# A change to a kernel

A Trainium2 kernel in Tile for eight cores. Each change is traced through the code before it is run; then its result is given, and at the end why.

## The inputs

From the reference program:

~~~python
D_MODEL = 1024
BATCH = 1
SEQ = 512
DEPTH = 2
GRID_W = 64
CTX_LEN = 256
N_BRANCH = 4
BRANCH_W = D_MODEL // 2
CONV_W = 3
MLSTM_HEADS = 4
MLSTM_HD = BRANCH_W // MLSTM_HEADS
MLSTM_CHUNK = 64
POOL_WINDOWS = (2, 4, 8, 16)
POOL_GW = BRANCH_W // len(POOL_WINDOWS)
ATT_HEAD_DIM = 64
ATT_Q_HEADS = BRANCH_W // ATT_HEAD_DIM
ATT_KV_HEADS = 2
ATT_WINDOW = 128
ATT_BLOCK = 128
ROPE_BASE = 10000.0
SC_W = BRANCH_W
D_FF = 2816
EPS = 1e-6
SPLITS = (BRANCH_W, BRANCH_W, BRANCH_W, BRANCH_W, 4 * MLSTM_HEADS,
          BRANCH_W,
          ATT_Q_HEADS * ATT_HEAD_DIM, ATT_KV_HEADS * ATT_HEAD_DIM, ATT_KV_HEADS * ATT_HEAD_DIM,
          SC_W, SC_W, SC_W,
          N_BRANCH * D_MODEL)
IN_WIDTH = sum(SPLITS)
kernel_name = 'hybrid_mlstm_pool_swa_conv_diffusion_block'
_drawn_inputs = setup_float32
def setup_float32(seed: int = 0) -> dict:
    key = jax.random.key(0)
    ks = jax.random.split(key, 20)
    D = D_MODEL
    nrm = lambda k, shape, s: jax.random.normal(k, shape, jnp.float32) * s
    x = nrm(ks[0], (BATCH, SEQ, D), 1.0)
    c = nrm(ks[1], (BATCH, D), 1.0)
    ctx = nrm(ks[2], (BATCH, CTX_LEN, D), 1.0)
    c_ctx = nrm(ks[3], (D,), 1.0)
    w_mod = nrm(ks[4], (DEPTH, D, 6 * D), 0.5 * D ** -0.5)
    b_mod = nrm(ks[5], (DEPTH, 6 * D), 0.01)
    norm_g = 1.0 + nrm(ks[6], (DEPTH, 4, D), 0.05)
    w_in = nrm(ks[7], (DEPTH, D, IN_WIDTH), D ** -0.5)
    mlstm_qk_conv = nrm(ks[8], (DEPTH, CONV_W, 2 * BRANCH_W), CONV_W ** -0.5)
    in_bias = nrm(ks[9], (DEPTH, 2, MLSTM_HEADS), 0.1)
    f_bias = jnp.linspace(3.0, 6.0, MLSTM_HEADS)[None, None] + nrm(ks[10], (DEPTH, 2, MLSTM_HEADS), 0.1)
    mlstm_gate_bias = jnp.concatenate([in_bias, f_bias], axis=1)
    pool_w = nrm(ks[11], (DEPTH, len(POOL_WINDOWS), POOL_GW, POOL_GW), POOL_GW ** -0.5)
    pool_scale = 1.0 + nrm(ks[12], (DEPTH, BRANCH_W), 0.05)
    attn_sink = nrm(ks[13], (DEPTH, ATT_Q_HEADS), 0.5)
    sconv_w = nrm(ks[14], (DEPTH, CONV_W, SC_W), CONV_W ** -0.5)
    w_branch = nrm(ks[15], (DEPTH, N_BRANCH, BRANCH_W, D), BRANCH_W ** -0.5)
    w_out = nrm(ks[16], (DEPTH, D, D), D ** -0.5)
    ffn_up = nrm(ks[17], (DEPTH, D, 2 * D_FF), D ** -0.5)
    ffn_conv = nrm(ks[18], (DEPTH, CONV_W, 2 * D_FF), CONV_W ** -0.5)
    ffn_down = nrm(ks[19], (DEPTH, D_FF, D), D_FF ** -0.5)
    return {'x': x, 'c': c, 'ctx': ctx, 'c_ctx': c_ctx, 'w_mod': w_mod, 'b_mod': b_mod, 'norm_g': norm_g,
            'w_in': w_in, 'mlstm_qk_conv': mlstm_qk_conv, 'mlstm_gate_bias': mlstm_gate_bias,
            'pool_w': pool_w, 'pool_scale': pool_scale, 'attn_sink': attn_sink, 'sconv_w': sconv_w,
            'w_branch': w_branch, 'w_out': w_out, 'ffn_up': ffn_up, 'ffn_conv': ffn_conv, 'ffn_down': ffn_down}
def setup_float32(seed=0):
    import zlib
    import numpy as np
    out = dict(_drawn_inputs(seed))
    spreads = {}
    factors = {}
    for name, (base, spread) in spreads.items():
        noise = np.random.default_rng([zlib.crc32(name.encode()), seed]).standard_normal(out[name].shape)
        drawn = base * np.exp(spread * noise) if base else spread * noise
        out[name] = jnp.asarray(drawn.astype(out[name].dtype))
    for name, factor in factors.items():
        out[name] = (out[name] * factor).astype(out[name].dtype)
    return out
def setup_inputs():
    return {k: jnp.asarray(v).astype(jnp.bfloat16) for k, v in setup_float32(0).items()}
~~~

## The kernel

This version passes the check below. Parts that the changes do not touch are left out, as marked.

~~~python
import numpy as np
import ml_dtypes
from concourse import bass, mybir
BF = mybir.dt.bfloat16
F32 = mybir.dt.float32
AF = mybir.ActivationFunctionType
OP = mybir.AluOpType
AX = mybir.AxisListType
GROUPS = [list(range(8))]
NEG = -1.0e30
EPS = 1e-6
SHARD8 = ("core_a", "core_b", "hbm")
def input_shard_spec():
    return {
        "x": (None, SHARD8, None),
        "ctx": (None, SHARD8, None),
    }
def _tables():
    bf = ml_dtypes.bfloat16
    i = np.arange(128)
    ident = np.eye(128, dtype=np.float32)
    perm = np.zeros((128, 128), np.float32)
# ... lines 23 to 40 left out
    for g, w in enumerate((2, 4, 8, 16)):
        hf = w // 2
        def band(sblk, tblk, nblk):
            T = nblk * 128
            s = sblk * 128 + i[:, None]
            tt = tblk * 128 + i[None, :]
            lo = np.clip(tt - hf, 0, T)
            hi = np.clip(tt + hf, 0, T)
            return np.where((s >= lo) & (s < hi), 1.0 / (hi - lo), 0.0) - (s == tt)
# ... lines 50 to 55 left out
def kernel(tc, ins, outs):
# ... lines 57 to 61 left out
    with tc.sbuf_pool(name="wp", bufs=1) as wp, \
# ... lines 63 to 68 left out
        V, S, G, PE = nc.vector, nc.scalar, nc.gpsimd, nc.tensor
        def after(load, gate):
            tc.add_manual_dep(load.ins, gate.ins.name, mybir.DependencyInfo(mybir.DependencyClass.Sync, mybir.DependencyReason.DATA), reason="pace")
            return load
        def gated(load, gate):
            return load if gate is None else after(load, gate)
        def mark():
            return len(nc.cur_bb.bb.instructions)
        def pin(start, eng):
            ins_ = [i for i in nc.cur_bb.bb.instructions[start:] if i.engine == eng]
            for a, b in zip(ins_, ins_[1:]):
                tc.add_manual_dep(b, a.name, mybir.DependencyInfo(mybir.DependencyClass.NoSync, mybir.DependencyReason.DATA), reason="order")
        def mm(out, lhsT, rhs, start, stop):
            return PE.matmul(out, lhsT=lhsT, rhs=rhs, start=start, stop=stop)
        def big():
            return pmm.tile([128, 1024], F32, tag="mm", name="mm")
        def small():
            return psm.tile([128, 512], F32, tag="sm", name="smp")
        ps = nc.sync.partition_id()
        pg = nc.gpsimd.partition_id()
        def wtile(j):
            return wp.tile([128, 1024], BF, tag="W%d" % j, name="W%d" % j)
        def mod_src(l, c0, n):
            return ins["w_mod"][l].rearrange("(k p) f -> p k f", p=128)[:, :, bass.ds(c0, n)]
        def load_mod_early(l, tiles, gate=None):
            ws = []
            for j, t_ in enumerate(tiles):
                w = wtile(t_)
                wv = w[:].rearrange("p (k f) -> p k f", k=4)
                gated(nc.sync.dma_start(out=wv, in_=mod_src(l, ps * 256, 256)[:, 4 * j:4 * j + 4, :]), gate)
                ws += [wv[:, k, :] for k in range(4)]
            return ws
        def load_mod_late(l, gate):
            src = mod_src(l, ps * 512 + 2048, 512)
            ws = []
            for k in range(8):
                w = modl[k][:, 512 * l:512 * l + 512]
                gated(nc.sync.dma_start(out=w, in_=src[:, k, :]), gate)
                ws.append(w)
            return ws
        def load_in(l, gates=None, only=None):
            gates = gates or {}
            src = ins["w_in"][l].rearrange("(k p) f -> p k f", p=128)
            W = {}
            def piece(name, width, parts, early=0):
                w = wp.tile([128, 8, width], BF, tag="w_" + name, name="w_" + name)
                for j, (o, n, c) in enumerate(parts):
                    gate = gates.get(name) if j >= early else None
                    ld = nc.sync.dma_start(out=w[:, :, o:o + n], in_=src[:, :, bass.ds(c, n)])
                    if gate is not None:
                        after(ld, gate)
                W[name] = w
            h, d = ps // 2, ps % 2
            if only is None or "tm" in only:
              piece("tm", 258, [(0, 128, h * 128 + 1024), (128, 1, d * 4 + h + 2048),
                                (129, 64, (ps // 4) * 64 + 3216), (193, 1, d * 4 + h + 2056),
                              (194, 64, ps * 64 + 2064)], 2 if l == 0 else 0)
            if only is None or "q" in only:
              piece("q", 128, [(0, 128, h * 128)])
            if only is None or "k" in only:
              piece("k", 128, [(0, 128, h * 128 + 512)])
            if only is None or "aqk" in only:
              piece("aqk", 128, [(0, 64, ps * 64 + 2576), (64, 64, (ps // 4) * 64 + 3088)])
            if only is None or "pp" in only:
              piece("pp", 128, [(0, 64, ps * 64 + 3856), (64, 64, ps * 64 + 4368)])
            if only is None or "op" in only:
              piece("op", 128, [(0, 64, ps * 64 + 1536), (64, 64, ps * 64 + 3344)])
            if only is not None and "g" not in only:
                return W
            w = wp.tile([128, 8, 512], BF, tag="w_g", name="w_g")
            for i in BR_ORDER:
                ld = nc.sync.dma_start(out=w[:, :, i * 128:i * 128 + 128], in_=src[:, :, bass.ds(ps * 128 + 4880 + i * 1024, 128)])
                if gates.get("g") is not None:
                    after(ld, gates["g"])
            W["g"] = w
            return W
        def load_mix(l, gate, free=(), order=None):
            wb = {}
            srcb = ins["w_branch"][l].rearrange("n (k p) f -> p (n k) f", p=128)
            srco = ins["w_out"][l].rearrange("(k p) f -> p k f", p=128)
            order = order or DN_ORDER
            for j in order:
                w = wtile(j)
                gated(nc.sync.dma_start(out=w[:], in_=srcb[:, j, :] if j < 16 else srco[:, j - 16, :]), None if j in free else gate)
                wb[j] = w
            return {"br": [wb[j] for j in range(16)], "o": [wb[j] for j in range(16, 24)]}
        BR_ORDER = [3, 1, 2, 0]
        DN_ORDER = [12, 13, 14, 15, 4, 5, 6, 7, 8, 9, 10, 11, 0, 1, 2, 3] + list(range(16, 24))
        def load_up(l, gate):
            wu = wp.tile([128, 8, 704], BF, tag="w_up", name="w_up")
            srcu = ins["ffn_up"][l].rearrange("(k p) f -> p k f", p=128)
            for i in range(2):
                gated(nc.sync.dma_start(out=wu[:, :, 352 * i:352 * i + 352], in_=srcu[:, :, bass.ds(ps * 352 + 2816 * i, 352)]), gate)
            return wu
        def load_dn(l, wd, pieces, gate):
            srcd = ins["ffn_down"][l].rearrange("(r f) e -> r f e", r=8)
            for (i, r) in pieces:
                P = 96 if i == 2 else 128
                w = wtile(24 + r if i == 0 else DN_ORDER[i * 8 - 8 + r])
                after(nc.sync.dma_start(out=w[0:P, :], in_=srcd[r, i * 128:i * 128 + P, :]), gate)
                wd[i, r] = w
        rowsA = cp.tile([128, 128], BF, name="rowsA")
        rowsB = cp.tile([128, 128], BF, name="rowsB")
        V.memset(rowsA[:], 0.0)
        cst = cp.tile([128, 1536], BF, name="cst")
# ... lines 174 to 180 left out
        maskE = cp.tile([128, 896], BF, name="maskE")
# ... lines 182 to 184 left out
        prow = cp.tile([1, 8], BF, name="prow")
# ... lines 186 to 192 left out
        identf = cp.tile([128, 128], F32, name="identf")
        V.tensor_copy(identf[:], ident)
        onesb = cp.tile([128, 128], BF, name="onesb")
        V.memset(onesb[:], 1.0)
        epst = cp.tile([128, 1], F32, name="epst")
        V.memset(epst[:], EPS)
        meanb = cp.tile([128, 128], BF, name="meanb")
        V.memset(meanb[:], 1.0 / 1024)
        onec = cp.tile([128, 1], F32, name="onec")
        V.memset(onec[:], 1.0)
        prmA = cp.tile([128, 128], F32, name="prmA")
        prmB = cp.tile([128, 128], F32, name="prmB")
        def flip(rows, prm):
            pt = psm.tile([128, 128], BF, tag="sm", name="ptr")
            PE.transpose(pt[:], rows[:], ident)
            V.tensor_copy(prm[:], pt[:])
        flip(rowsB, prmB)
        normg = prmB[:, 16:80].rearrange("p (l i k) -> p l i k", l=2, i=4)
        def qkc(l, t, a):
            c = 64 + l * 6 + t * 2 + a
            return prmA[:, c:c + 1]
        def fcv(l, t, g, i):
            c = 76 + 12 * i + l * 6 + t * 2 + g
            return prmA[:, c:c + 1]
        def scv(l, t):
            c = 112 + l * 3 + t
            return prmA[64:128, c:c + 1]
        def pscale(l):
            return prmA[:, 118 + l:119 + l]
        bmod = [prmB[:, 80:128], prmA[:, 0:48]]
        pbc = cp.tile([128, 8], F32, name="pbc")
        sink8 = cp.tile([128, 2], F32, name="sink8")
        maskM = cp.tile([128, 896], BF, name="maskM")
        band = cp.tile([128, 5, 128], BF, name="band")
        wpool = cp.tile([64, 2, 128], BF, name="wpool")
        tri = cp.tile([128, 896], BF, name="tri")
        cth = cp.tile([128, 16], F32, name="cth")
        S.activation(cth[:], prmB[:, 0:16], AF.Tanh, scale=0.5)
        dmy = cp.tile([128, 1], F32, name="dmy")
        def preload(func, src):
            if func == AF.Copy:
                return S.copy(dmy[:], src)
            return S.activation(dmy[:], src, func, scale=0.0, bias=epst[:])
        preload(AF.Abs_reciprocal_sqrt, cth[:, 0:1])
        cs1 = cp.tile([128, 16], F32, name="cs1")
        V.scalar_tensor_tensor(cs1[:], cth[:], 1.0, prmB[:, 0:16], OP.add, OP.mult)
        scol = cp.tile([128, 8, 2], BF, name="scol")
# ... lines 240 to 255 left out
        def late_setup(gate):
            gated(nc.sync.dma_start(out=maskM[:], in_=masks_d[bass.ds(1 - ps % 2, 1), :, :].squeeze(0)), gate)
            gated(nc.sync.dma_start(out=cst[:, 128:1536], in_=consts_d[:, 128:1536]), gate)
            gated(nc.sync.dma_start(out=band[:], in_=bands_d[bass.ds(ps // 2, 1), :, :, :].squeeze(0)), gate)
            gated(nc.sync.dma_start(out=wpool[:], in_=ins["pool_w"].rearrange("l g c d -> (g c) l d")[bass.ds(ps * 64, 64), :, :]), gate)
            flip(rowsA, prmA)
            pb = small()
            mm(pb[:, 0:8], onesb[0:1, :], prow[:], True, True)
            V.tensor_copy(pbc[:], pb[:, 0:8])
            for l in range(2):
                V.tensor_scalar(sink8[:, l:l + 1], pbc[:, 4 * l + 2:4 * l + 3], 8.0, None, OP.mult)
        def win(tab, blk, c0, w):
            o = 384 - blk * 128 + c0
            return tab[:, o:o + w]
        def bcast(out, in_, pattern, which):
            kw = {"repeat": pattern} if which == "ag" else {"rearrange": pattern}
            return out, in_, kw
        def exchange(items):
            with tc.collective(replica_groups=GROUPS, shared_outs=[o for o, _, _ in items], sems=len(items)) as cc:
                sems = cc.sems
                incs = []
                for (o, i_, kw), sem in zip(items, sems):
                    incs.append(cc.remote_dma_broadcast_einops(o, i_, remote_sem=sem, **kw))
                for (o, i_, kw), sem, inc in zip(items, sems, incs):
                    cc.wait_inc(sem, inc, acquire=[o])
        def mod_mm(parts, tag):
# ... lines 282 to 290 left out
            loc = cp.tile([128, 2 * nch], F32, tag="modloc" + tag, name="modloc")
            g_ = V.tensor_copy(loc[:], pm[:, 0:2 * nch])
            alls = cp.tile([128, 8, 2 * nch], F32, tag="modall" + tag, name="modall")
            return alls, loc, g_
        def mod_item(alls, loc):
            return bcast(alls[:], loc[:], "R p f -> S p R f", "ag")
        mods = [cp.tile([128, 6, 8, 2], F32, name="modsm%d" % l) for l in range(2)]
        def gb(l, i):
            return normg[:, l, i, :].unsqueeze(2).to_broadcast([128, 8, 2])
        def badd(l, alls, o, a, n, gate):
            md = cp.tile([128, 8, n, 2], F32, tag="mod%d" % n, name="mod")
            b_ = bmod[l][:, a:a + 8 * n].rearrange("p (r i) -> p r i", i=n).unsqueeze(3).to_broadcast([128, 8, n, 2])
            gated(V.tensor_tensor(md[:], alls[:, :, o:o + 2 * n].rearrange("p r (i w) -> p r i w", w=2), b_, OP.add), gate)
            return md[:].rearrange("p r i w -> p (r i) w")
        def mod_early(l, alls, o, gate=None):
            md = badd(l, alls, o, 0, 2, gate)
            g_ = V.scalar_tensor_tensor(mods[l][:, 0], md[:, 8:16, :], 1.0, gb(l, 0), OP.add, OP.mult)
            V.tensor_copy(mods[l][:, 1], md[:, 0:8, :])
            return g_
        def mod_late(l, alls, o, gate=None):
            md = badd(l, alls, o, 16, 4, gate)
            V.tensor_tensor(mods[l][:, 2], md[:, 0:8, :], gb(l, 1), OP.mult)
            V.scalar_tensor_tensor(mods[l][:, 3], md[:, 16:24, :], 1.0, gb(l, 2), OP.add, OP.mult)
            V.tensor_copy(mods[l][:, 4], md[:, 8:16, :])
            V.tensor_tensor(mods[l][:, 5], md[:, 24:32, :], gb(l, 3), OP.mult)
        def mcol(l, j, which, sl, w):
            return mods[l][:, j, sl, which:which + 1].to_broadcast([128, sl.stop - sl.start, w])
        xrX = cp.tile([128, 8, 64], F32, name="xrX")
        xrC = cp.tile([128, 8, 32], F32, name="xrC")
        def rstd_of(sq, w, c):
            st = small()
            for k in range(8):
                mm(st[:, 0:w], meanb[:], sq[:, k, :], k == 0, k == 7)
            rs = t2.tile([128, w], BF, tag="rs%d" % c, bufs=1, name="rs")
            S.activation(rs[:], st[:, 0:w], AF.Abs_reciprocal_sqrt, bias=epst[:])
            return rs
        def bc8(rs, w):
            return rs[:].unsqueeze(1).to_broadcast([128, 8, w])
        def halves(w):
            return [slice(0, 4), slice(4, 8)] if w > 32 else [slice(0, 8)]
        def send_u(u, w, c):
            uT = apool.tile([128, 8, 8, w], BF, tag="uTc" if c else "uTx", name="uT")
            exchange([bcast(uT[:], u[:], "R p k t -> S p k R t", "ag")])
            return uT
        def res_stream(c, src, hs, xr, l, j, which, w, between=None):
            sq = apool.tile([128, 8, w], BF, tag="sqc" if c else "qk0", name="sq")
            mg = apool.tile([128, 8, w], BF, tag="cmg" if c else "nmb", name="mg")
            al = slice(0, 8)
            S.activation(sq[:], src, AF.Square, scale=hs)
            V.scalar_tensor_tensor(mg[:], src, hs, mcol(l, j, which, al, w), OP.mult, OP.mult)
            rs = rstd_of(sq, w, c)
            if between is not None:
                between()
            V.tensor_tensor(mg[:], mg[:], bc8(rs, w), OP.mult)
            return mg
        def u_stream(c, mg, xr, l, j, which, w, func, between=None):
            sq = apool.tile([128, 8, w], BF, tag="sqc" if c else "qk0", name="sq")
            for sl in halves(w):
                V.tensor_tensor(xr[:, sl, :], xr[:, sl, :], mg[:, sl, :], OP.add)
                S.activation(sq[:, sl, :], xr[:, sl, :], AF.Square)
            xa = apool.tile([128, 8, w], BF, tag="cmg" if c else "nmb", name="xa")
            V.tensor_tensor(xa[:], xr, mcol(l, j, which, slice(0, 8), w), OP.mult)
            rs = rstd_of(sq, w, c)
            if between is not None:
                between()
            ub = apool.tile([128, 8, w], BF, tag="cub" if c else "qk1", name="ub")
            V.tensor_tensor(ub[:], xa[:], bc8(rs, w), OP.mult)
            u = apool.tile([128, 8, w], BF, tag="Pc" if c else "Pac", name="u")
            gate = V.tensor_tensor(u[:], ub[:], mcol(l, j + 1, which, slice(0, 8), w), OP.add)
            uT = send_u(u, w, c)
            if func is not None:
                gate = preload(func, u[:, 0, 0:1])
            return uT, gate
        ysA = cp.tile([128, 8, 3, 96], BF, name="ysA")
        V.memset(ysA[64:128, :, 2, :], 0.0)
        ysH = cp.tile([128, 8, 96], BF, name="ysH")
        ka = cp.tile([65, 768], BF, name="ka")
        V.memset(ka[64:65, :], 1.0)
        qa = cp.tile([65, 768], BF, name="qa")
        def rx(ap512):
            return ap512.rearrange("p (r t) -> p r t", r=8)
        def conv3(y, src, l_taps, p0, p1, ctx):
            w0, w2 = l_taps
            V.scalar_tensor_tensor(y[p0:p1, 1:512], src[:, 0:511], w0, y[p0:p1, 1:512], OP.mult, OP.add)
            V.scalar_tensor_tensor(y[p0:p1, 0:511], src[:, 1:512], w2, y[p0:p1, 0:511], OP.mult, OP.add)
            if ctx:
                V.scalar_tensor_tensor(y[p0:p1, 513:768], src[:, 512:767], w0, y[p0:p1, 513:768], OP.mult, OP.add)
                V.scalar_tensor_tensor(y[p0:p1, 512:767], src[:, 513:768], w2, y[p0:p1, 512:767], OP.mult, OP.add)
        def layer(l, first_u, hooks):
# ... lines 380 to 383 left out
            NT = 768 if full else 512
            nblk = 6 if full else 4
            uTx, uTc, gate = first_u
            W, WR = hooks["u"](gate)
            def gemm(pt, w, c0, M, ctx, ks=range(8)):
                if ctx and last:
                    for k in ks:
                        mm(rx(pt[0:M, 512:768]), w[:, k, c0:c0 + M], uTc[:, k], k == 0, k == 7)
                for k in ks:
                    mm(rx(pt[0:M, 0:512]), w[:, k, c0:c0 + M], uTx[:, k], k == 0, k == 7)
                    if ctx and not last:
                        mm(rx(pt[0:M, 512:768]), w[:, k, c0:c0 + M], uTc[:, k], k == 0, k == 7)
            def c6(tag, dt=F32, shape=(128, 6)):
                return sm.tile(list(shape), dt, tag=tag, name=tag)
            tm = apool.tile([128, 6, 258], BF, tag="tm", name="tm")
            gts = sm.tile([128, 6, 2], F32, tag="gts", name="gts")
# ... lines 400 to 422 left out
            def conv_in(nm, a):
                ctx = full or a == 1
                N = 768 if ctx else 512
                pt = big()
                gemm(pt, W[nm], 0, 128, ctx)
                return pt, N, ctx
            def conv_mid(a, st):
                pt, N, ctx = st
                y = t2.tile([128, 768], F32, tag="cy", name="cy")
                S.activation(y[:, 0:N], pt[:, 0:N], AF.Identity, scale=qkc(l, 1, a))
                conv3(y, pt, (qkc(l, 0, a), qkc(l, 2, a)), 0, 128, ctx)
                th = t2.tile([128, 768], BF, tag="cth2", name="cth2")
                S.activation(th[:, 0:N], y[:, 0:N], AF.Tanh, scale=0.5)
                return y, th, N
            def conv_end(a, st):
                y, th, N = st
                o = apool.tile([128, 768], BF, tag="qk%d" % a, name="qkm")
                V.scalar_tensor_tensor(o[:, 0:N], th[:, 0:N], 1.0, y[:, 0:N], OP.add, OP.mult)
                return o
# ... lines 442 to 464 left out
            qkr = apool.tile([128, 768], BF, tag="qkr", name="qkr")
# ... lines 466 to 468 left out
            def gcol(b):
                return (pgx, b) if b < 4 else (pgc, b - 4)
# ... lines 471 to 473 left out
            with tc.high_priority():
                M = c6("M")
                cmax = sm.tile([128, 1], F32, tag="cmax", name="cmax")
                cm0 = sm.tile([128, 1], F32, tag="cm0", name="cm0")
                V.tensor_reduce(cm0[:], pgc[:, 0:256], AX.X, OP.max)
                V.tensor_scalar(cmax[:], cm0[:], 0.0, None, OP.max)
                junk = t2.tile([128, 512], BF, tag="ra", bufs=1, name="junk")
# ... lines 481 to 494 left out
            ra = t2.tile([128, 512], BF, tag="ra", bufs=1, name="ra")
            V.tensor_tensor(ra[:], qkr[:, 0:512], cosT, OP.mult)
            rb = t2.tile([128, 512], BF, tag="rb", bufs=1, name="rb")
# ... lines 498 to 503 left out
            p11 = t2.tile([128, 768], BF, tag="cth2", name="p11")
            S.copy(p11[0:64, 0:NT], ptp[64:128, 0:NT])
            prd = apool.tile([128, 768], BF, tag="prd", name="prd")
# ... lines 507 to 514 left out
            nmb = apool.tile([128, 768], F32, tag="nmb", name="nmb")
# ... lines 516 to 518 left out
            yc = t2.tile([128, 768], F32, tag="cy", name="yc")
# ... lines 520 to 539 left out
            plT = t2.tile([64, 768], BF, tag="cth2", name="plT")
            S.copy(plT[:, 0:NT], ppl[0:64, 0:NT])
            gsend = apool.tile([128, 4, 8, 96], BF, tag="gsend", name="gsend")
            grec = [apool.tile([128, 8, n], BF, tag="grec%d" % i, name="grec") for i in range(4)]
            def gate_chunks(which):
                for i in which:
                    pt = big()
                    for c in range(4):
                        gemm(pt, W["g"], i * 128, 128, full, range(2 * c, 2 * c + 2))
                        if c < 3:
                            yield
                    S.activation(gsend[:, i, :, 0:64], rx(pt[:, 0:512]), AF.Tanh, scale=0.5)
                    if full:
                        S.activation(gsend[:, i, :, 64:96], rx(pt[:, 512:768]), AF.Tanh, scale=0.5)
                    yield
            def gate_send(which, more=()):
                exchange([bcast(grec[i][:], gsend[:, i, :, 0:n], "R p S t -> S p R t", "a2a") for i in which] + list(more))
            chunks = gate_chunks(BR_ORDER[:2])
            def fill(k=1):
                for _ in range(k):
                    if next(chunks, 0) == 0:
                        return
# ... lines 562 to 589 left out
            nmx = sm.tile([128, 6], BF, tag="nmx", name="nmx")
# ... lines 591 to 594 left out
            Pm = apool.tile([128, 6, 512], BF, tag="Pm", name="Pm")
            Pc = apool.tile([128, 2, 256], BF, tag="Pc", name="Pc")
            Pa = apool.tile([128, 6, 512], BF, tag="Pa", name="Pa")
            Pac = apool.tile([128, 2, 256], BF, tag="Pac", name="Pac")
            CS = 128.0 ** -0.5 / 4
# ... lines 600 to 603 left out
            def p_exp(blk):
                dst, s0, sb, q0, N, mask = blk
                e = t2.tile([128, 512], BF, tag="e", name="e")
                nonlocal ge
                if mask is not None:
                    ag = t2.tile([128, 768], F32, tag="cy", name="arg")
                    (G if sb % 2 == 0 else V).tensor_tensor(ag[:, 0:N], nmb[:, q0:q0 + N], mask, OP.add)
                    ge = S.activation(e[:, 0:N], ag[:, 0:N], AF.Exp, bias=g[:, sb:sb + 1])
                else:
                    S.activation(e[:, 0:N], nmb[:, q0:q0 + N], AF.Exp, bias=g[:, sb:sb + 1])
                return e
            def p_mul(blk, e):
                dst, s0, sb, q0, N, mask = blk
                sp = small()
                mm(sp[:, 0:N], kT[:, s0:s0 + 128], qT[:, q0:q0 + N], True, True)
                V.scalar_tensor_tensor(dst, sp[:, 0:N], CS, e[:, 0:N], OP.mult, OP.mult)
            def st_local(kb):
                lo, hi = max(0, kb - 1), min(3, kb + 1)
                wd = (hi - lo + 1) * 128
                sp = small()
                mm(sp[:, 0:wd], ka[:, kb * 128:(kb + 1) * 128], qa[:, lo * 128:(hi + 1) * 128], True, False)
                if kb > 0:
                    mm(sp[:, 0:128], ident, mU, False, kb == 3)
                if kb < 3:
                    mm(sp[:, wd - 128:wd], ident, mL, False, True)
                S.activation(Pa[:, kb, lo * 128:(hi + 1) * 128], sp[:, 0:wd], AF.Exp, scale=0.125)
            def st_ctx(cb, own):
                sp = small()
                if own:
                    mm(sp[:, 0:256], ka[:, 512 + cb * 128:640 + cb * 128], qa[:, 512:768], True, True)
                    S.activation(Pac[:, cb, :], sp[:, 0:256], AF.Exp, scale=0.125)
                else:
                    mm(sp[:], ka[:, 512 + cb * 128:640 + cb * 128], qa[:, 0:512], True, True)
                    S.activation(Pa[:, 4 + cb, :], sp[:], AF.Exp, scale=0.125)
# ... lines 638 to 663 left out
            ytm = apool.tile([128, 6, 192], BF, tag="ytm", name="ytm")
            po = small()
            pov = po[:, 0:nblk * 65].rearrange("p (b c) -> p b c", c=65)
            for nb in range(nblk):
# ... lines 668 to 671 left out
                else:
                    for cb in range(2):
                        mm(pov[:, nb, :], Pac[:, cb, (nb - 4) * 128:(nb - 3) * 128], tm[:, 4 + cb, 129:194], cb == 0, cb == 1)
            dna = c6("dna")
            V.tensor_tensor(dna[:, 0:nblk], pov[:, :, 64], esk[:, 0:nblk], OP.add)
# ... lines 677 to 679 left out
            hb = nblk // 2
            ph = big()
            phv = ph[:].rearrange("p (b f) -> p b f", b=2)[:, :, 0:hb * 129].rearrange("p b (i c) -> p b i c", c=129)
            for tb in range(nblk):
                ov = phv[:, tb // hb, tb % hb, :]
                if tb < 4:
                    for sb in range(6):
                        mm(ov, Pm[:, sb, tb * 128:(tb + 1) * 128], tm[:, sb, 0:129], sb == 0, sb == 5)
                else:
                    for cb in range(2):
                        mm(ov, Pc[:, cb, (tb - 4) * 128:(tb - 3) * 128], tm[:, 4 + cb, 0:129], cb == 0, cb == 1)
            pat = psm.tile([128, 768], BF, tag="sm", name="pat")
            for b in range(nblk):
                PE.transpose(pat[0:64, b * 128:(b + 1) * 128], ytm[:, b, 128:192], ident)
            S.copy(ysA[0:64, :, 1, 0:64], rx(pat[0:64, 0:512]))
            if full:
                S.copy(ysA[0:64, :, 1, 64:96], rx(pat[0:64, 512:768]))
            den = phv[:, :, :, 128]
            def v6(t):
                return t[:, 0:nblk].rearrange("p (b i) -> p b i", b=2)
# ... lines 700 to 706 left out
            ptb = psm.tile([128, 768], BF, tag="sm", name="ptb")
            for b in range(nblk):
                PE.transpose(ptb[:, b * 128:(b + 1) * 128], ytm[:, b, 0:128], ident)
            V.tensor_scalar(ysH[:, :, 0:64], rx(ptb[:, 0:512]), 0.5, None, OP.mult)
            if full:
                V.tensor_scalar(ysH[:, :, 64:96], rx(ptb[:, 512:768]), 0.5, None, OP.mult)
            chunks = gate_chunks(BR_ORDER[2:])
            fill(16)
            yrA = apool.tile([128, 8, 3, n], BF, tag="Pa", name="yrA")
            yrH = apool.tile([128, 8, n], BF, tag="prd", name="yrH")
# ... lines 717 to 730 left out
            ys = apool.tile([128, 16, n], BF, tag="nmb", name="ys")
# ... lines 732 to 737 left out
            of = t2.tile([128, 4, 96], BF, tag="rb", bufs=1, name="of")
# ... lines 739 to 741 left out
            hsum = t2.tile([128, 4, 96], BF, tag="ra", bufs=1, name="hsum")
            gh = V.tensor_tensor(hsum[:, :, 0:n], hp[:, :, 0, :], hp[:, :, 1, :], OP.add)
            V.scalar_tensor_tensor(ys[:, 0:4, :], of[:, :, 0:n], 1.0, hsum[:, :, 0:n], OP.add, OP.mult)
            mg = apool.tile([128, 8, n], BF, tag="qkr", name="mgd")
            def branch_mm(si, bi, pp_):
                c, xr, t0, w = streams[si]
                br = BR_ORDER[bi]
                for k in range(4):
                    for dt_ in range(8):
                        mm(pp_[:, dt_ * w:(dt_ + 1) * w], WR["br"][br * 4 + k][:, dt_ * 128:(dt_ + 1) * 128], ys[:, br * 4 + k, t0:t0 + w],
                           k == 0 and dt_ == 0, k == 3 and dt_ == 7)
            def branch_gate(si, bi, pp_):
                c, xr, t0, w = streams[si]
                acc = mg[:, :, t0:t0 + w]
                if bi == 0:
                    pr_ = acc
                else:
                    pt_ = t2.tile([128, 8, w], BF, tag="prod%d" % si, name="prod")
                    pr_ = pt_[:]
                g_ = V.scalar_tensor_tensor(pr_, grec[BR_ORDER[bi]][:, :, t0:t0 + w], 1.0, pp_[:, 0:8 * w].rearrange("p (d t) -> p d t", t=w), OP.add, OP.mult)
                if bi > 0:
                    V.tensor_tensor(acc, acc, pr_, OP.add)
                return g_
            hooks["late"]()
            m0_ = mark()
            gp0 = None
            for bi in range(4):
                pp_ = small()
                branch_mm(0, bi, pp_)
                gp0 = branch_gate(0, bi, pp_) if gp0 is None else (branch_gate(0, bi, pp_), gp0)[1]
            hooks["merge"](gp0)
            if full:
                load_dn(l, wdn, [(0, r) for r in range(4)], gp0)
            c_, x_, t_, w_ = streams[0]
            preload(AF.Abs_reciprocal_sqrt, mg[:, 7, t_ + w_ - 1:t_ + w_])
            us = []
            hooks["gap"]()
            pws = [small(), None]
            s1t = [big(), big(), small(), small()]
            def w_out(si, dts):
                c, xr, t0, w = streams[si]
                for dt_ in dts:
                    for k in range(8):
                        mm(pws[si][:, dt_ * w:(dt_ + 1) * w], WR["o"][k][:, dt_ * 128:(dt_ + 1) * 128], mg[:, k, t0:t0 + w], k == 0, k == 7)
            def res_mix(si, between=None):
                c, xr, t0, w = streams[si]
                return res_stream(c, pws[si][:, 0:8 * w].rearrange("p (k t) -> p k t", t=w), 0.5, xr, l, 2, int(t0 == 64), w, between)
            def u_mix(si, m_, between=None):
                c, xr, t0, w = streams[si]
                u_, gate = u_stream(c, m_, xr, l, 3, int(t0 == 64), w, None if c else AF.Silu, between)
                us.append(u_)
                return gate
            w_out(0, range(8))
            branch_mm(1, 0, s1t[0])
            rm0 = res_mix(0, lambda: branch_gate(1, 0, s1t[0]))
            branch_mm(1, 1, s1t[1])
            branch_mm(1, 2, s1t[2])
            gc = u_mix(0, rm0, lambda: branch_gate(1, 1, s1t[1]))
            branch_mm(1, 3, s1t[3])
            for bi in range(2, 4):
                branch_gate(1, bi, s1t[bi])
            pin(m_, V.engine)
            load_dn(l, wdn, [(0, r) for r in range(4, 8)] if full else [(1, r) for r in range(4)], gc)
            hooks["gc"](gc)
            pws[1] = small()
            w_out(1, range(8))
            pin(m0_, PE.engine)
            gate2 = u_mix(1, res_mix(1))
            load_dn(l, wdn, [(1, r) for r in range(0 if full else 4, 8)] + [(2, r) for r in range(8)], gate2)
            hooks["ffn"](gate2)
            hsx = apool.tile([128, 3, 8, 64], BF, tag="gsend", name="hsx")
            V.memset(hsx[96:128, 2, :, :], 0.0)
            hsC = apool.tile([128, 8, 3, 32], BF, tag="prd", name="hsC") if full else None
            if not full:
                diag = apool.tile([128, 3, 3, 128], BF, tag="ytm", name="diag")
                for i in range(3):
                    for t_ in range(3):
                        V.tensor_scalar(diag[:, i, t_, :], ident, fcv(l, t_, 0, i), None, OP.mult)
            if full:
                V.memset(hsC[96:128, :, 2, :], 0.0)
            def up(pt, i, gv, P, u):
                for k in range(8):
                    mm(pt, WR["up"][:, k, gv * 352 + i * 128:gv * 352 + i * 128 + P], u[:, k], k == 0, k == 7)
            def conv_up(pt, y, i, gv, P, T):
                S.activation(y[0:P, 0:T], pt[0:P, 0:T], AF.Identity, scale=fcv(l, 1, gv, i)[0:P])
                V.scalar_tensor_tensor(y[0:P, 1:T], pt[0:P, 0:T - 1], fcv(l, 0, gv, i)[0:P], y[0:P, 1:T], OP.mult, OP.add)
                V.scalar_tensor_tensor(y[0:P, 0:T - 1], pt[0:P, 1:T], fcv(l, 2, gv, i)[0:P], y[0:P, 0:T - 1], OP.mult, OP.add)
            PS = (128, 128, 96)
            pts = {}
            if full:
                for i in range(3):
                    P = PS[i]
                    ys_ = []
                    for gv in range(2):
                        pt = small()
                        up(rx(pt[0:P, 0:256]), i, gv, P, us[0])
                        y = t2.tile([128, 256], F32, tag=("e", "cv")[gv], name="fyc")
                        conv_up(pt, y, i, gv, P, 256)
                        ys_.append(y)
                    sl = t2.tile([128, 256], BF, tag="slc", name="slc")
                    S.activation(sl[0:P, :], ys_[0][0:P, :], AF.Silu)
                    gC = V.tensor_tensor(hsC[0:P, :, i, :], rx(sl[0:P, :]), rx(ys_[1][0:P, :]), OP.mult)
                hrC = apool.tile([128, 8, 3, 32], BF, tag="ytm", name="hrC")
                exchange([bcast(hrC[:].rearrange("p r i t -> p r (i t)"), hsC[:].rearrange("p r i t -> p r (i t)"), "R p S f -> S p R f", "a2a")])
            else:
                for i in range(3):
                    if i < 2:
                        pb_ = big()
                        pts[i, 0], pts[i, 1] = pb_[:, 0:512], pb_[:, 512:1024]
                    else:
                        pts[i, 0], pts[i, 1] = small(), small()
                    for gv in range(2):
                        up(rx(pts[i, gv][0:PS[i], 0:512])[:, :, 0:32], i, gv, PS[i], us[0])
            hrecs = []
            for i in range(3):
                P = PS[i]
                ys_ = []
                for gv in range(2):
                    if full:
                        pt = big() if gv == 0 else small()
                        up(rx(pt[0:P, 0:512]), i, gv, P, us[1])
                    else:
                        pt = pts[i, gv]
                        up(rx(pt[0:P, 0:512])[:, :, 32:64], i, gv, P, us[1])
                    if gv == 0:
                        sl = t2.tile([128, 512], BF, tag="cth2", name="sl")
                    if gv == 0 and not full:
                        h_ = t2.tile([128, 512], BF, tag="e", name="hpre")
                        S.copy(h_[0:P, :], pt[0:P, 0:512])
                        y = small()
                        for j_, (o_, i_, w_) in enumerate(((0, 0, 512), (1, 0, 511), (0, 1, 511))):
                            mm(y[0:P, o_:o_ + w_], diag[0:P, i, (1, 0, 2)[j_], 0:P], h_[0:P, i_:i_ + w_], j_ == 0, j_ == 2)
                    else:
                        y = t2.tile([128, 512], F32, tag="cy" if gv == 0 or not full else "cy2", bufs=2 if gv == 0 or not full else 1, name="fy")
                        conv_up(pt, y, i, gv, P, 512)
                    ys_.append(y)
                    if gv == 0:
                        S.activation(sl[0:P, :], y[0:P, :], AF.Silu)
                gx = V.tensor_tensor(hsx[0:P, i, :, :], rx(sl[0:P, :]), rx(ys_[1][0:P, :]), OP.mult)
                if i < 2:
                    hooks["hx"](i, gx)
                hr = apool.tile([128, 8, 64], BF, tag=("tm", "Pm", "Pa")[i], name="hrec%d" % i)
                exchange([bcast(hr[:], hsx[:, i], "R p S t -> S p R t", "a2a")])
                hrecs.append(hr)
            preload(AF.Abs_reciprocal_sqrt, hsx[:, 2, 0, 0:1])
            hooks["hx"](2, preload(AF.Copy, hrecs[2][:, 0, 0:1]))
            pdt = big()
            pds = [pdt[:, 0:512], pdt[:, 512:1024]]
            def down_x(i, dts):
                for dt_ in dts:
                    for r in range(8):
                        mm(pds[1][:, dt_ * 64:(dt_ + 1) * 64], wdn[i, r][0:PS[i], dt_ * 128:(dt_ + 1) * 128], hrecs[i][0:PS[i], r, :],
                           i == 0 and r == 0 and dt_ == 0, i == 2 and r == 7 and dt_ == 7)
            srcx = pds[1].rearrange("p (k t) -> p k t", t=64)
            if full:
                for dt_ in range(8):
                    for i in range(3):
                        for r in range(8):
                            mm(pds[0][:, dt_ * 32:(dt_ + 1) * 32], wdn[i, r][0:PS[i], dt_ * 128:(dt_ + 1) * 128], hrC[0:PS[i], r, i, :], i == 0 and r == 0, i == 2 and r == 7)
                down_x(0, range(3))
                m0 = hooks["res"](pds[0][:, 0:256].rearrange("p (k t) -> p k t", t=32), streams[0])
                down_x(0, range(3, 7))
                hooks["out"](m0, streams[0])
                down_x(0, range(7, 8))
            else:
                down_x(0, range(8))
            down_x(1, range(8))
            down_x(2, range(8))
            hooks["out"](hooks["res"](srcx, streams[1]), streams[1])
        alls0, loc0, g0 = mod_mm([(wmod0, 2)], "e")
        exchange([mod_item(alls0, loc0)])
        W0 = load_in(0, {"tm": g0}, only=("tm",))
        late_params()
        ptx = psm.tile([128, 8, 96], BF, tag="sm", name="ptx")
        for k in range(8):
            PE.transpose(ptx[:, k, :], xin[:, k * 128:(k + 1) * 128], cst[0:96, 0:96])
        uTx0 = apool.tile([128, 8, 8, 64], BF, tag="uTx", name="uTx")
        uTc0 = apool.tile([128, 8, 8, 32], BF, tag="uTc", name="uTc")
# ... lines 920 to 923 left out
        for (c, xr, t0, w) in ((0, xrX, 0, 64), (1, xrC, 64, 32)):
            sq0 = apool.tile([128, 8, w], BF, tag="sqc" if c else "qk0", name="sq")
# ... lines 926 to 928 left out
            xn = apool.tile([128, 8, w], BF, tag="cmg" if c else "nmb", name="xn")
            V.tensor_tensor(xn[:], xr[:], bc8(rs0, w), OP.mult)
            ub0 = apool.tile([128, 8, w], BF, tag="cub" if c else "qk1", name="ub")
            u_ = apool.tile([128, 8, w], BF, tag="Pc" if c else "Pac", name="u")
            V.tensor_tensor(ub0[:], xn[:], sm0[:, 0, :, c:c + 1].to_broadcast([128, 8, w]), OP.mult)
            gu = V.tensor_tensor(u_[:], ub0[:], sm0[:, 1, :, c:c + 1].to_broadcast([128, 8, w]), OP.add)
            gate0 = gu if c == 0 else gate0
            u0s.append((u_, w, c))
        pin(m_, V.engine)
        exchange([bcast(t_[:], u_[:], "R p k t -> S p k R t", "ag") for t_, (u_, w, c) in zip((uTx0, uTc0), u0s)])
        preload(AF.Exp, u0s[1][0][:, 0, 0:1])
        warm = small()
        warmsrc = W0["tm"][:].rearrange("p k f -> p (k f)")
        for _ in range(8):
            mm(warm[:], u0s[0][0][:, 0:2, :].rearrange("p k t -> p (k t)"), warmsrc[:, 0:512], True, True)
        box = {}
        modl = []
        def u0(gate):
            W0.update(load_in(0, {"q": gate}, only=("q",)))
            gated(nc.sync.dma_start(out=maskE[:], in_=masks_d[bass.ds(ps % 2, 1), :, :].squeeze(0)), gate)
            W0.update(load_in(0, {"k": gate}, only=("k",)))
            late_setup(gate)
            W0.update(load_in(0, {m: gate for m in ("aqk", "pp", "op")}, only=("aqk", "pp", "op")))
            W0.update(load_in(0, {"g": gate}, only=("g",)))
            modl.extend(wtile(24 + k) for k in range(8))
            box["wl0"] = load_mod_late(0, gate)
            WR = load_mix(0, gate)
            box["we"] = load_mod_early(1, (32, 33), gate)
            box["wl1"] = load_mod_late(1, gate)
            WR["up"] = load_up(0, gate)
            return W0, WR
        def tm0(gate):
            V.tensor_scalar(tri[:], maskE[:], -1.0, None, OP.is_ge)
        def mid0():
            box["m0"] = mod_mm([(box["wl0"], 4)], "l0")[:2]
            return [mod_item(*box["m0"])]
        def late0():
            mod_late(0, box["m0"][0], 0)
        def gap0():
            box["m1"] = mod_mm([(box["we"], 2), (box["wl1"], 4)], "l1")[:2]
        def ffn0(gate):
            exchange([mod_item(*box["m1"])])
            mod_early(1, box["m1"][0], 0, gate)
            mod_late(1, box["m1"][0], 4, gate)
        def hx0(i, gate):
            names = ((), ("aqk",), ("pp", "op"))[i]
            if names:
                box["W1"].update(load_in(1, {m: gate for m in names}, only=names))
        def merge0(gate):
            box["W1"] = load_in(1, {m: gate for m in ("tm", "q")}, only=("tm", "q"))
        def gc0(gate):
            box["W1"].update(load_in(1, {"k": gate}, only=("k",)))
        first = []
        def res0(src, stream):
            c, xr, t0, w = stream
            return res_stream(c, src, 1.0, xr, 0, 5, int(t0 == 64), w)
        def out0(m_, stream):
            c, xr, t0, w = stream
            first.extend(u_stream(c, m_, xr, 1, 0, int(t0 == 64), w, None if c else AF.Exp))
        layer(0, (uTx0, uTc0, gate0), {"u": u0, "tm": tm0, "mid": mid0, "gap": gap0, "late": late0, "merge": merge0, "gc": gc0, "ffn": ffn0, "hx": hx0, "res": res0, "out": out0})
        first1 = (first[2], first[0], first[3])
        def u1(gate):
            box["W1"].update(load_in(1, {"g": gate}, only=("g",)))
            WR = load_mix(1, gate, free=())
            WR["up"] = load_up(1, gate)
            return box["W1"], WR
        def nop(*a):
            return ()
        def res1(src, stream):
            box["src"] = src
        layer(1, first1, {"u": u1, "tm": nop, "mid": nop, "gap": nop, "late": nop, "merge": nop, "gc": nop, "ffn": nop, "hx": nop, "res": res1, "out": nop})
        xb = apool.tile([128, 8, 64], BF, tag="qk1", name="xb")
        mgf = res_stream(0, box["src"], 1.0, xrX[:], 1, 5, 0, 64)
        for sl in halves(64):
            V.tensor_tensor(xb[:, sl, :], xrX[:, sl, :], mgf[:, sl, :], OP.add)
        items = []
        for hh in range(2):
            po = psm.tile([64, 512], BF, tag="sm", name="po")
            for k in range(4):
                PE.transpose(po[:, k * 128:(k + 1) * 128], xb[:, 4 * hh + k, :], ident)
            fin = apool.tile([64, 512], BF, tag=("Pc", "Pac")[hh], name="fin")
            (V.tensor_copy if hh == 0 else S.copy)(fin[:], po[:])
            allf = apool.tile([64, 8, 512], BF, tag=("uTx", "gsend")[hh], name="allf%d" % hh)
# ... lines 1012 to 1016 left out
~~~

## The check

Each version is built for the chip and then run in the instruction-level simulator with its race detector on. The run must end, and the outputs must be finite and agree with the reference within bounds. A version can fail by a data race, a semaphore race, a deadlock, NaN or inf, wrong values, a read of memory that it has not written, or a refusal by the build. The simulator fills memory that was never written with NaN and refuses most reads of bytes that still belong to an earlier tile. Tile gives a tile its slot at its first write; tiles of one tag take their slots in the order in which the code first writes them, while other ready work may be reordered; a deadlock over slots is found when the kernel is built. The race detector takes semaphore waits and drains, with what follows from them, as order. Queue order serves between TensorE's matmuls and transposes, except in the row-tile case below; on another engine it does not order a compute instruction's write after an earlier compute instruction's read, whatever the distance. It also counts as data races, when nothing orders them, two engines on one PSUM bank and 32-partition quadrant, reads included; two matmuls from different row tiles of one tiling mode into one bank and quadrant; and two Pool instructions in which different Q7 cores both read or both write the same 16 partitions, the cores being counted from each operand's start partition. A wait on an engine's compute instruction covers its earlier compute instructions. Most reads of SBUF or PSUM bytes last written under another tensor's name are refused, padding included.

## Change 1, to the kernel above

~~~diff
--- before.py
+++ after.py
@@ -770,14 +770,13 @@
                 branch_mm(0, bi, pp_)
                 gp0 = branch_gate(0, bi, pp_) if gp0 is None else (branch_gate(0, bi, pp_), gp0)[1]
             hooks["merge"](gp0)
-            if full:
-                load_dn(l, wdn, [(0, r) for r in range(4)], gp0)
             c_, x_, t_, w_ = streams[0]
             preload(AF.Abs_reciprocal_sqrt, mg[:, 7, t_ + w_ - 1:t_ + w_])
             us = []
-            hooks["gap"]()
+            s1t = [big(), big(), small(), small()]
             pws = [small(), None]
-            s1t = [big(), big(), small(), small()]
+            branch_mm(1, 0, s1t[0])
+            branch_gate(1, 0, s1t[0])
             def w_out(si, dts):
                 c, xr, t0, w = streams[si]
                 for dt_ in dts:
@@ -786,27 +785,49 @@
             def res_mix(si, between=None):
                 c, xr, t0, w = streams[si]
                 return res_stream(c, pws[si][:, 0:8 * w].rearrange("p (k t) -> p k t", t=w), 0.5, xr, l, 2, int(t0 == 64), w, between)
+            def up(pt, i, gv, P, u):
+                for k in range(8):
+                    mm(pt, WR["up"][:, k, gv * 352 + i * 128:gv * 352 + i * 128 + P], u[:, k], k == 0, k == 7)
+            PS = (128, 128, 96)
+            pts = {}
+            def first_up(j):
+                i, gv = divmod(j, 2)
+                if full:
+                    pts[i, gv] = (big() if i == 0 else small())[:, 0:256]
+                    up(rx(pts[i, gv][0:PS[i], :]), i, gv, PS[i], us[0])
+                else:
+                    if i < 2 and gv == 0:
+                        pb_ = big()
+                        pts[i, 0], pts[i, 1] = pb_[:, 0:512], pb_[:, 512:1024]
+                    elif i == 2:
+                        pts[i, gv] = small()
+                    up(rx(pts[i, gv][0:PS[i], 0:512])[:, :, 0:32], i, gv, PS[i], us[0])
             def u_mix(si, m_, between=None):
                 c, xr, t0, w = streams[si]
                 u_, gate = u_stream(c, m_, xr, l, 3, int(t0 == 64), w, None if c else AF.Silu, between)
                 us.append(u_)
                 return gate
             w_out(0, range(8))
-            branch_mm(1, 0, s1t[0])
-            rm0 = res_mix(0, lambda: branch_gate(1, 0, s1t[0]))
             branch_mm(1, 1, s1t[1])
+            rm0 = res_mix(0, lambda: branch_gate(1, 1, s1t[1]))
             branch_mm(1, 2, s1t[2])
-            gc = u_mix(0, rm0, lambda: branch_gate(1, 1, s1t[1]))
+            gc = u_mix(0, rm0, lambda: branch_gate(1, 2, s1t[2]))
             branch_mm(1, 3, s1t[3])
-            for bi in range(2, 4):
-                branch_gate(1, bi, s1t[bi])
+            branch_gate(1, 3, s1t[3])
+            hooks["gap"]()
             pin(m_, V.engine)
-            load_dn(l, wdn, [(0, r) for r in range(4, 8)] if full else [(1, r) for r in range(4)], gc)
-            hooks["gc"](gc)
+            load_dn(l, wdn, [(int(last), r) for r in range(8 if full else 4)], gc)
             pws[1] = small()
             w_out(1, range(8))
+            first_up(0)
+            rm1 = res_mix(1)
+            first_up(1)
+            first_up(2)
+            gate2 = u_mix(1, rm1)
+            first_up(3)
+            first_up(4)
+            first_up(5)
             pin(m0_, PE.engine)
-            gate2 = u_mix(1, res_mix(1))
             load_dn(l, wdn, [(1, r) for r in range(0 if full else 4, 8)] + [(2, r) for r in range(8)], gate2)
             hooks["ffn"](gate2)
             hsx = apool.tile([128, 3, 8, 64], BF, tag="gsend", name="hsx")
@@ -819,22 +840,16 @@
                         V.tensor_scalar(diag[:, i, t_, :], ident, fcv(l, t_, 0, i), None, OP.mult)
             if full:
                 V.memset(hsC[96:128, :, 2, :], 0.0)
-            def up(pt, i, gv, P, u):
-                for k in range(8):
-                    mm(pt, WR["up"][:, k, gv * 352 + i * 128:gv * 352 + i * 128 + P], u[:, k], k == 0, k == 7)
             def conv_up(pt, y, i, gv, P, T):
                 S.activation(y[0:P, 0:T], pt[0:P, 0:T], AF.Identity, scale=fcv(l, 1, gv, i)[0:P])
                 V.scalar_tensor_tensor(y[0:P, 1:T], pt[0:P, 0:T - 1], fcv(l, 0, gv, i)[0:P], y[0:P, 1:T], OP.mult, OP.add)
                 V.scalar_tensor_tensor(y[0:P, 0:T - 1], pt[0:P, 1:T], fcv(l, 2, gv, i)[0:P], y[0:P, 0:T - 1], OP.mult, OP.add)
-            PS = (128, 128, 96)
-            pts = {}
             if full:
                 for i in range(3):
                     P = PS[i]
                     ys_ = []
                     for gv in range(2):
-                        pt = small()
-                        up(rx(pt[0:P, 0:256]), i, gv, P, us[0])
+                        pt = pts[i, gv]
                         y = t2.tile([128, 256], F32, tag=("e", "cv")[gv], name="fyc")
                         conv_up(pt, y, i, gv, P, 256)
                         ys_.append(y)
@@ -843,15 +858,6 @@
                     gC = V.tensor_tensor(hsC[0:P, :, i, :], rx(sl[0:P, :]), rx(ys_[1][0:P, :]), OP.mult)
                 hrC = apool.tile([128, 8, 3, 32], BF, tag="ytm", name="hrC")
                 exchange([bcast(hrC[:].rearrange("p r i t -> p r (i t)"), hsC[:].rearrange("p r i t -> p r (i t)"), "R p S f -> S p R f", "a2a")])
-            else:
-                for i in range(3):
-                    if i < 2:
-                        pb_ = big()
-                        pts[i, 0], pts[i, 1] = pb_[:, 0:512], pb_[:, 512:1024]
-                    else:
-                        pts[i, 0], pts[i, 1] = small(), small()
-                    for gv in range(2):
-                        up(rx(pts[i, gv][0:PS[i], 0:512])[:, :, 0:32], i, gv, PS[i], us[0])
             hrecs = []
             for i in range(3):
                 P = PS[i]
@@ -975,25 +981,23 @@
             if names:
                 box["W1"].update(load_in(1, {m: gate for m in names}, only=names))
         def merge0(gate):
-            box["W1"] = load_in(1, {m: gate for m in ("tm", "q")}, only=("tm", "q"))
-        def gc0(gate):
-            box["W1"].update(load_in(1, {"k": gate}, only=("k",)))
+            box["W1"] = load_in(1, {m: gate for m in ("tm", "q", "k")}, only=("tm", "q", "k"))
         first = []
+        def nop(*a):
+            return ()
         def res0(src, stream):
             c, xr, t0, w = stream
             return res_stream(c, src, 1.0, xr, 0, 5, int(t0 == 64), w)
         def out0(m_, stream):
             c, xr, t0, w = stream
             first.extend(u_stream(c, m_, xr, 1, 0, int(t0 == 64), w, None if c else AF.Exp))
-        layer(0, (uTx0, uTc0, gate0), {"u": u0, "tm": tm0, "mid": mid0, "gap": gap0, "late": late0, "merge": merge0, "gc": gc0, "ffn": ffn0, "hx": hx0, "res": res0, "out": out0})
+        layer(0, (uTx0, uTc0, gate0), {"u": u0, "tm": tm0, "mid": mid0, "gap": gap0, "late": late0, "merge": merge0, "gc": nop, "ffn": ffn0, "hx": hx0, "res": res0, "out": out0})
         first1 = (first[2], first[0], first[3])
         def u1(gate):
             box["W1"].update(load_in(1, {"g": gate}, only=("g",)))
             WR = load_mix(1, gate, free=())
             WR["up"] = load_up(1, gate)
             return box["W1"], WR
-        def nop(*a):
-            return ()
         def res1(src, stream):
             box["src"] = src
         layer(1, first1, {"u": u1, "tm": nop, "mid": nop, "gap": nop, "late": nop, "merge": nop, "gc": nop, "ffn": nop, "hx": nop, "res": res1, "out": nop})
~~~

### Trace

1. The diff, hunk by hunk.
 - The `load_dn` of `(0, r)`, r 0 to 3, gated by `gp0` is deleted (tags W24 to W27).
 - `hooks["gap"]()` moves from before `pws` to after `branch_gate(1, 3, ...)`.
 - `s1t` is created before `pws`; `branch_mm(1, 0)` and `branch_gate(1, 0)` move ahead of `w_out(0)` (tags "mm", "sm"; columns of `mg`).
 - `up`, `PS` and `pts` move up, and `first_up(j)` is new: j 0 to 5 is (i, gv).
 - Branches 1, 2 and 3 of stream 1 shift one place later among the fillers.
 - One `load_dn` gated by `gc` replaces two; the `gc` hook call goes.
 - `first_up` calls are interleaved with `res_mix(1)` and `u_mix(1)`, all before `pin(m0_, PE.engine)`.
 - The full branch takes `pts[i, gv]` in place of `small()`; the non-full prefill block is deleted.
 - `merge0` now loads "k" too, `gc0` goes, and `nop` is defined earlier.

2. W24 to W31. In layer 0 `modl.extend(wtile(24 + k) for k in range(8))` holds the late mod weights, and `gap0` reads their second half through `box["wl1"]`. Do the new `(0, r)` loads overwrite them first? In the new text `hooks["gap"]()` precedes `load_dn(l, wdn, [(int(last), r) for r in range(8 if full else 4)], gc)`. The new W24 tile is therefore requested after the last traced read of the old one, and its slot is given only after that release. PE reaches the gap without needing any load queued behind these: `wl1` and `we` were queued in `u0`. The reverse edge, gap waiting on `load_dn`, does not exist. No cycle.

3. Coverage of `wdn`. Not last: (0, 0..7) at `gc`; then (1, 0..7) and (2, 0..7) at `gate2`, 24 pieces. Last: (1, 0..3) at `gc`, then (1, 4..7) and (2, 0..7), the same pieces as before; (0, r) of the last layer is not in the diff. `int(last)` gives 0 where `full` holds, provided `full` and `last` are opposites. Their assignments are left out, but the old line chose (0, ·) by `full`, and `hrC` and `conv_in` use `full` for the context. For the last layer, (1, 0..3) takes `DN_ORDER[0..3]` = W12 to W15, which are branch 3's weights, read by `branch_mm(·, 0)`; both those reads are traced earlier.

4. The moved stream-1 branch. `branch_gate(1, 0)` writes `mg[:, :, t0:t0 + w]` with stream 1's t0, while `w_out(0)` reads stream 0's columns. Every bi is run once for stream 1: bi 0 directly, bi 1 in `res_mix(0)`, bi 2 in `u_mix(0)`, bi 3 after. Each follows its own `branch_mm`, with bi 0 first, so `acc` is written before `tensor_tensor(acc, acc, pr_, OP.add)`. `w_out(1)` comes after all four.

5. Accumulation in those tiles. `start` is true only for k 0 and dt_ 0, and the output spans 8·w ≤ 512 columns, which is one bank. Between start and stop no other matmul targets that bank, since each `branch_mm` is issued whole. The Trainium skill's PSUM page says that `first_mm` clears bits over the whole bank, not data; later column ranges find clear bits and overwrite on k 0, then add. Sound.

6. Slots of tag "sm" in program order: four `pp_`; `pws[0]`; `st` of `res_mix(0)`; `s1t[2]`; `st` of `u_mix(0)`; `s1t[3]`; perhaps `pm` of the gap (`mod_mm` is partly left out); `pws[1]`; `st` of `res_mix(1)`; in layer 0 `pts[1,0]`, `st` of `u_mix(1)`, `pts[1,1]`, `pts[2,0]`, `pts[2,1]`. The pool sizes are left out. The question is whether four held `pts` can strand PE, which is pinned in order. With four slots they just fit. With three, `first_up(5)` would wait for `pts[1,0]`, which `conv_up` reads. That `conv_up` needs `pts[0,*]`, `pts[1,0]` and SBUF tiles only, and nothing in `pin(m0_, PE.engine)` or `pin(m_, V.engine)` orders it after `first_up(5)`. `pin(m_, V.engine)` is called before `first_up` and so does not touch those Vector instructions. No cycle either way.

7. Slots of tag "mm": `s1t[0]` and `s1t[1]` are released by the gates of bi 0 and bi 1, both before `first_up(0)`. Layer 0 then takes two bigs for `pts[0,0]` and `pts[0,1]`; layer 1 takes one big at j 0 (both gv share it) and one at j 2. j 1 and j 3 skip allocation because `gv == 0` is false, and j 4 and 5 take a small each. The next `big()` is in the x loop of layer 0, whose PE write waits for `conv_up` of context i 0; that has no dependence on the x loop.

8. Shapes. Full: `pts[i, gv] = (...)[:, 0:256]`, and `rx` gives [P, 8, 32] against `us[0][:, k]` of [128, 8, 32]. `conv_up(pt, y, i, gv, P, 256)` slices `pt[0:P, 0:255]` and `pt[0:P, 1:256]`, within 256. Last: `rx(pts[...][0:P, 0:512])[:, :, 0:32]` writes half the columns; the later `up` writes 32:64 with its own start, which clears bits and leaves data. The first half is complete by then, so nothing is lost. `S.copy(h_...)` and `conv_up` then read 512 written columns. Context tiles are read in columns 0 to 255 only, all written.

9. `us[0]` is appended in `u_mix(0)`, before `first_up(0)`. PE now sits at `first_up(0)` until the first exchange lands, with stream 1's `rstd_of` matmuls behind it. Could that form a ring across cores? The first exchange needs only `u` of stream 0, which each core forms before any `first_up`; no core's send waits for `first_up`. The second exchange waits for `first_up(0..2)`, hence for the first. It is an acyclic chain.

10. SBUF reuse. `us[0]` is tag uTc and its next holder, in layer 0, is written at `hooks["out"]`, later. `res_mix(1)` takes tag "nmb", which `ys` held: the last `ys` reader is `branch_mm(1, 3)`, before it. `sq` and `u` tags of stream 1 are unchanged. `WR["up"]` comes from `hooks["u"]`, queued long before, and its load depends on nothing behind `first_up`.

11. The gap on its engines. `mod_mm` ends with `V.tensor_copy(loc[:], pm...)`, before `pin(m_, V.engine)` as formerly; its PE part follows `branch_mm(1, 3)`. `box["m1"]` is set before `ffn0` reads it in `exchange([mod_item(*box["m1"])])`.

12. Moving "k". `merge0` asks for "tm", "q" and "k", each gated by `gp0`. The old `w_k` was last read by `conv_in` much earlier in layer 0. `box["W1"]` still collects aqk, pp and op in `hx0` and g in `u1`. The `gc` key remains but is never called. `nop` is defined before both `layer` calls.

13. Bank conflicts between engines. `conv_up` has ScalarE and then VectorE on one `pts` tile. The VectorE ops also read and write `y`, written by the `S.activation`, so they follow it. In layer 1 gv 0 and gv 1 of i 0 and 1 sit in separate banks of one big, and those of i 2 in a small each, so `up` for one gv does not meet reads of the other. The partition-96 outputs of `up` start at partition 0 as before, and all its K are 128, so its row tiles do not differ.

14. Weighing. No step found a wrong value, an unordered access or a ring. The riskiest new access is the four held small context tiles under pinned PE order; step 6 closes it, because the reader of `pts[1,0]`, whose slot the last `first_up` would wait for, needs nothing from that `first_up`. Residual doubt lies in unprinted pool sizes and `mod_mm`. The forecast is a pass.

Verdict before the run: it passes the check (chance of passing: 85 in 100).

### Result

The version passed the check.

## Why change 1 passed

A near version read memory that it had not written, or went out of bounds:

~~~text
concourse.bass_interp.WorkerFailure: Worker process crashed during simulation: 1 (exit code 1), 2 (exit code 1), 3 (exit code 1), 4 (exit code 1), 5 (exit code 1), 6 (exit code 1), 7 (exit code 1), 8 (exit code 1)
Worker 1 raised RuntimeError: Attempt to read data for psum tensor mm_1236 (id: 67) accessed memory that's potentially conflicting with
- mm_1032 (line 84, id: 61)
~~~

From that version to this one:

~~~diff
--- before.py
+++ after.py
@@ -809,6 +809,6 @@
                 return gate
             w_out(0, range(8))
+            branch_mm(1, 1, s1t[1])
             rm0 = res_mix(0, lambda: branch_gate(1, 1, s1t[1]))
-            branch_mm(1, 1, s1t[1])
             branch_mm(1, 2, s1t[2])
             gc = u_mix(0, rm0, lambda: branch_gate(1, 2, s1t[2]))
~~~

The place where the near version broke is the tile `s1t[1]`. Its matmuls are written by `branch_mm(1, 1, s1t[1])`, and its reader is handed over as the callback `lambda: branch_gate(1, 1, s1t[1])`. `res_stream` calls that callback as `between()`, while `res_mix(0, ...)` is still running. So the matmuls must be traced before `res_mix(0, ...)` is called; in this version they stand on the line just above it.

The near version has the same two lines swapped. There `branch_gate` reads `pp_[:, 0:8 * w]` of a "mm" tile that nothing has written under its own name. Its slot still carries bytes of an earlier "mm" tile, and the message says this: a read of `mm_1236` conflicts with `mm_1032`. Which call made `mm_1236` is not printed; `s1t[1]` is the likely one, being a `big()` whose read the swap puts first. The rule, that most reads of bytes last written under another tensor's name are refused, comes from the check.

The other fillers keep the same order: `branch_mm(1, 2, s1t[2])` stands before `u_mix(0, ...)`, and branches 0 and 3 are written directly before their gates. Each `first_up(j)` likewise precedes the `conv_up` or second `up` on its `pts`.

On a chip. No chip run of this version is shown, and a pass in the simulator leaves that open.

The trace in hindsight. The forecast was right. Step 4 decided it: "Each follows its own `branch_mm`" is the property the near version lacks, though the step, which places bi 1 "in `res_mix(0)`", did not spell out that `branch_mm(1, 1, ...)` must therefore be traced before that call.

Step 14 named the four held context tiles as the riskiest access; the near run shows the write of `s1t[1]` before its callback as a place that did break.

Step 6 left pool sizes open and step 11 rested on the partly unprinted `mod_mm`; the pass settles both for this check, the deadlock over slots at the build. Step 3 inferred that `full` and `last` are opposites from their uses, the assignments being unprinted.

One statement of step 1 is false: it says that branches 1, 2 and 3 of stream 1 shift one place later among the fillers. The diff moves the gate of branch 1 earlier, from `u_mix(0)` to `res_mix(0)`, and that of branch 2 earlier, from the loop after `u_mix(0)` into it, while branch 3 stays after `u_mix(0)`. Step 4 gives the new places correctly, so the forecast did not rest on the error.

To carry over. When a change shifts work items handed over as callbacks, check for each one that the call that writes its tile is traced before the function that invokes the callback, since the call's position, not the callback's text, sets the order.
